# A change to a kernel

A Trainium2 kernel in raw Bass. Each change is traced through the code before it is run; then its result is given, and at the end why.

## The inputs

From the reference program:

~~~python
D_MODEL = 1024
BATCH = 1
SEQ = 128
DEPTH = 1
DEC_BATCH = 1
DEC_SEQ = 256
PAST_LEN = 128
GRID_W = 64
EPS = 1e-6
GLA_HEADS = 4
GLA_DK = 64
GLA_DV = 128
GLA_GATE_RANK = 16
GLA_GATE_NORM = 16.0
GLA_CHUNK = 32
GLA_KEY_W = GLA_HEADS * GLA_DK
GLA_VAL_W = GLA_HEADS * GLA_DV
MLA_HEADS = 4
Q_LORA = 256
KV_LORA = 128
NOPE_DIM = 64
ROPE_DIM = 32
V_DIM = 128
QK_DIM = NOPE_DIM + ROPE_DIM
MLA_OUT_W = MLA_HEADS * V_DIM
ROPE_THETA = 10000.0
ATTN_BLOCK = 128
MIX_W = GLA_VAL_W + MLA_OUT_W
IN_WIDTHS = (GLA_KEY_W, GLA_KEY_W, GLA_VAL_W, GLA_VAL_W, GLA_GATE_RANK, GLA_GATE_RANK, Q_LORA, KV_LORA, ROPE_DIM)
D_IN = sum(IN_WIDTHS)
N_EXPERTS = 64
TOP_K = 8
N_GROUPS = 8
TOPK_GROUPS = 4
D_EXPERT = 256
ROUTED_SCALE = 2.5
MOE_BLOCK = 128
kernel_name = 'hybrid_gla_mla_moe_diffusion_step'
~~~

The reference program's inputs, by name, type and shape:

~~~text
x_prompt: float32 [1, 128, 1024]
x_sample: float32 [1, 256, 1024]
c: float32 [1, 1024]
state_gla_fwd: float32 [1, 1, 4, 64, 128]
state_gla_bwd: float32 [1, 1, 4, 64, 128]
cache_mla_ckv: float32 [1, 1, 128, 128]
cache_mla_krope: float32 [1, 1, 128, 32]
c_ctx: float32 [1024]
w_ada: float32 [1, 1024, 6144]
b_ada: float32 [1, 6144]
g_norm1: float32 [1, 1024]
g_norm2: float32 [1, 1024]
w_in: float32 [1, 1024, 1984]
w_gk_fwd: float32 [1, 16, 256]
b_gk_fwd: float32 [1, 256]
w_gk_bwd: float32 [1, 16, 256]
b_gk_bwd: float32 [1, 256]
g_gla_out: float32 [1, 128]
g_q_lora: float32 [1, 256]
w_uq: float32 [1, 256, 384]
g_kv_lora: float32 [1, 128]
w_ukv: float32 [1, 128, 768]
g_qk_q: float32 [1, 96]
g_qk_k: float32 [1, 96]
w_out: float32 [1, 1024, 1024]
w_router: float32 [1, 1024, 64]
b_router: float32 [1, 64]
w_exp_gate: float32 [1, 64, 1024, 256]
w_exp_up: float32 [1, 64, 1024, 256]
w_exp_down: float32 [1, 64, 256, 1024]
w_sh_gate: float32 [1, 1024, 256]
w_sh_up: float32 [1, 1024, 256]
w_sh_down: float32 [1, 256, 1024]
~~~

## The kernel

This version passes the check below. Parts that the changes do not touch are left out, as marked.

~~~python
from contextlib import ExitStack
import numpy as np
import concourse.bass as bass
from concourse import mybir
F32 = mybir.dt.float32
F32R = mybir.dt.float32r
BF16 = mybir.dt.bfloat16
I32 = mybir.dt.int32
ALU = mybir.AluOpType
ACT = mybir.ActivationFunctionType
AX = mybir.AxisListType
P = 128
# ... lines 13 to 15 left out
TOK = NT * P
EPS = 1e-6
GH, GDK, GDV = 4, 64, 128
MH, NOPE, ROPE, VD = 4, 64, 32, 128
QK = NOPE + ROPE
# ... lines 21 to 38 left out
def shape_constants():
    i = np.arange(P)
    ident = np.eye(P, dtype=np.float32)
    before = (i[:, None] <= i[None, :]).astype(np.float32)
    after = (i[:, None] >= i[None, :]).astype(np.float32)
# ... lines 44 to 46 left out
    pos = np.arange(2 * P)
    ang = np.stack([(pos // GRID_W)[:, None] * freq, (pos % GRID_W)[:, None] * freq], 1)
# ... lines 49 to 64 left out
    step = np.broadcast_to(SLOT * np.arange(TOK // SLOT), (P, TOK // SLOT))
    four = np.broadcast_to(4 * np.arange(NOVER // 4), (P, NOVER // 4))
    token = np.broadcast_to((TOK - np.arange(TOK)).astype(np.float32), (P, TOK))
    mine = (i[:, None] // QTR == (np.arange(2 * QPU) % QPU)[None, :]).astype(np.float32)
    number = TOK - i[:, None] - P * np.arange(NT)[None, :]
# ... lines 70 to 74 left out
for _n, _w in (("ident", P), ("before", P), ("after", P), ("strict", P), ("cos", 2 * ROPE), ("sin", 2 * ROPE),
               ("slot", PAIR), ("earlier", NG * NG), ("ones", P), ("token", TOK), ("mine", 2 * QPU), ("number", NT),
               ("over", NOVER), ("percol", 1), ("minus", NE), ("rankof", QMAIN), ("qoff", QMAIN + QOVER),
               ("step", TOK // SLOT), ("four", NOVER // 4)):
# ... lines 79 to 86 left out
for _n, _w in (("g_gla_out", GDV), ("g_q_lora", QL), ("g_kv_lora", KL), ("g_qk_q", QK), ("g_qk_k", QK), ("b_router", NE)):
# ... lines 88 to 94 left out
def build(nc, A, O):
    ctx = ExitStack()
    with ctx:
# ... lines 98 to 105 left out
        prob = at("prob", 10, [P, MH, TOK])
        cqT = at("cqT", 16, [P, 2, TOK])
        ckvnT = at("ckvnT", 19, [P, 4 * P])
        hT = at("hT", 22, [P, NC, TOK])
        probT = at("probT", 22, [P, MH, NT, P])
        prob0 = at("prob0", 28, [P, MH, P])
        prob0T = at("prob0T", 30, [P, MH, P])
# ... lines 113 to 116 left out
        key = at("key", 58.875, [P, 4, MH, QK])
        qry = at("qry", 64.875, [P, NT, MH, QK])
        keyT = at("keyT", 69.375, [QK, MH, 4 * P])
        qryT = at("qryT", 77.375, [QK, MH, TOK])
# ... lines 121 to 130 left out
        decay_p = at("decay_p", 94, [P, 4, TOK])
        decay_m = at("decay_m", 100, [P, 4, TOK])
        kend = at("kend", 106, [P, 4, 2, P])
        kendT = at("kendT", 110, [P, 4, 2, P])
        attn = at("attn", 114, [P, 2, 2, 2, P])
        state0 = at("state0", 118, [P, 2, 2, GDV])
        state1 = at("state1", 120, [P, 4, 2, GDV])
        ada1 = at("ada1", 156, [P, NC, 2, 512])
        ada2 = [at("ada2a", 156, [P, 2 * D]), at("ada2b", 179, [P, 2 * D])]
        w_uq = at("w_uq", 164, [P, 2, MH * QK])
# ... lines 141 to 145 left out
        qkT = at("qkT", 199, [P, 4, TOK])
# ... lines 147 to 149 left out
        sq2 = at("sq2", 34, [P, 4 * MH * QK])
# ... lines 151 to 185 left out
        lrT = at("lrT", 7.5, [32, TOK])
# ... lines 187 to 191 left out
        nmax, psum_p, rden = sm(NT, MH), sm(NT, MH), sm(NT, MH)
        gsm = sm(3, 12)
        gex = sm(3, 12)
        gtot = sm(2, NT)
        gqs = at("gqs", 9.0, [P, QK])
# ... lines 197 to 203 stand in the diff
        S = {n: sem(n) for n in names}
        ada1_in = [sem(f"ada1_in{k}") for k in range(NC)]
        ada2_in = [sem(f"ada2_in{k}") for k in range(2)]
        gt1 = at("gt1", 164, [P, 2, D])
        add2 = at("add2", 172, [P, 2, D])
# ... lines 209 to 214 left out
        h2T = at("h2T", 62, [P, NC, TOK])
# ... lines 216 to 235 left out
        place = at("place", 193, [P, 2, TOK], F32R)
# ... lines 237 to 247 left out
        h2_dram = nc.dram_tensor("h2_spill", [TOK, D], F32, kind="Internal").ap()
# ... lines 249 to 270 left out
        cmpc = rtile(TOK // SLOT)
# ... lines 272 to 294 left out
        misc = (["lrT"] + [f"z{k}" for k in range(4)] + ["ckvT", "cqT0", "cqT1"]
                + [f"kv{t}{n}" for t in range(4) for n in range(2)] + [f"qm{t}" for t in range(NT)]
                + [f"keyT{h}" for h in range(MH)] + [f"qryT{h}" for h in range(MH)]
                + ["A00", "A01", "kendT0", "kendT1", "U0", "U1", "p0T", "o0"] + [f"p1T{h}" for h in range(MH)]
                + ["A10", "A11", "pv0", "pv1", "o1", "mT00", "mT01"] + [f"p2T{h}" for h in range(MH)]
# ... lines 300 to 305 stand in the diff
        wo = [f"wo{t}{n}" for t in range(NT) for n in range(2)] + [f"sg{t}" for t in range(NT)]
        wo_no = {n: k for k, n in enumerate(wo)}
        hr = [f"{n}{t}{x}" for t in range(NT) for n, x in (("h", 0), ("h", 1), ("r", ""))] \
            + [f"sa{t}" for t in range(NT)] + [f"sd{t}{n}" for t in range(NT) for n in range(2)]
        hr_no = {n: k for k, n in enumerate(hr)}
        NADA = 16
        def mbank(n, w=512):
            return ps[:, 5 + misc_no[n] % 3, 0:w]
# ... lines 314 to 323 left out
        def _(sp):
            def load(dst, src, s, n=16):
                sp.dma_start(dst, src).then_inc(S[s], n)
            load(keep[:], A["c_keep"], "consts_in")
            load(x_sb[:, 0, :], A["x_prompt"][0], "x_in")
            load(x_sb[:, 1:3, :], A["x_sample"][0].rearrange("(t p) d -> p t d", p=P), "x_in")
            load(cols[:, 0:44], A["c_cols"], "cols_in")
            w_ada = rows_pc(A["w_ada"][0], 6 * D)
            w_in = A["w_in"][0].rearrange("(c p) n -> p c n", p=P)
            low, high = slice(0, NC // 2), slice(NC // 2, NC)
            for h in range(2):
                for c in range(NC):
                    if h:
                        sp.wait_ge(S["ada1_used"], c + 1)
# ... lines 338 to 344 left out
            load(tconst[:], A["c_trunk"], "consts_in")
            load(rows[:], A["c_rows"].partition_broadcast(P), "consts_in")
            load(wgk[:], A["c_wgk"], "consts_in")
            load(krope[:, 3, :], A["cache_mla_krope"][0, 0], "cache_in")
            load(ckvn[:, 3, :], A["cache_mla_ckv"][0, 0], "cache_in")
            load(w_v[:], w_in[:, :, 512:1024], "w_v_in")
            load(w_g[:], w_in[:, :, 1024:1536], "w_g_in")
            sp.wait_ge(S["ada1_used"], 2 * NC)
            load(w_uq[:], A["w_uq"][0].rearrange("(p c) n -> p c n", c=2), "w_u_in")
            load(w_ukv[:], A["w_ukv"][0], "w_u_in")
            bias = A["b_ada"][0:1, 2 * D:].rearrange("a (j n m) -> a j n m", n=4, m=512)
# ... lines 356 to 358 left out
            for n in range(2):
                load(g2m[32 * n:32 * n + 2], A["g_norm2"][0:1, n * 512:(n + 1) * 512].partition_broadcast(2), "brow_in")
            for k in range(NADA):
# ... lines 362 to 365 left out
                if k == 7:
                    sp.wait_ge(S["proj_done"], proj_no["qk3"] + 1)
                    load(state0[:, 0], A["state_gla_fwd"][0, 0].rearrange("(b h) k v -> (h k) b v", h=2), "state_in")
                    load(state0[:, 1], A["state_gla_bwd"][0, 0].rearrange("(b h) k v -> (h k) b v", h=2), "state_in")
                    sp.wait_ge(S["ckv_ready"], 1)
# ... lines 371 to 373 left out
            load(w_out[:], rows_pc(A["w_out"][0], D), "w_out_in")
# ... lines 375 to 379 left out
            sp.wait_ge(S["out_done"], 32)
            load(x1[:, 0, :], A["x_prompt"][0], "x10_in")
            sp.wait_ge(S["mod_out"], 16 * 8)
            for s in range(2):
                load(gt1[:, s], mod_dram[0, s:s + 1].partition_broadcast(P), "gt1_in")
# ... lines 385 to 391 stand in the diff
            sp.dma_start(x1[:, 1:3, :], A["x_sample"][0].rearrange("(t p) d -> p t d", p=P)).then_inc(S["x1_in"], 16)
            sp.wait_ge(S["misc_done"], misc_no["o2"] + 1)
            sp.wait_ge(S["out_done"], 64)
            sp.dma_start(w_router[:], rows_pc(A["w_router"][0], NE)).then_inc(S["w_router_in"], 16)
            for s in range(2):
# ... lines 397 to 405 left out
            def gate_of(e):
                return A["w_exp_gate"][0, e].rearrange("(p c) n -> p c n", c=NC)
            def up_of(e):
                return A["w_exp_up"][0, e].rearrange("(p c) n -> p c n", c=NC)
            def down_of(e):
                return A["w_exp_down"][0, e].rearrange("(p c) n -> p c n", c=2)
# ... lines 412 to 414 left out
            sp.dma_start(w_shgu[:, 0], rows_pc(A["w_sh_gate"][0], DE)).then_inc(S["shgu_in"], 16)
            sp.dma_start(w_shgu[:, 1], rows_pc(A["w_sh_up"][0], DE)).then_inc(S["shgu_in"], 16)
            sp.dma_start(late[:], A["c_late"]).then_inc(S["late_in"], 16)
# ... lines 418 to 421 left out
            sp.dma_start(w_shd[:], A["w_sh_down"][0].rearrange("(p c) n -> p c n", c=2)).then_inc(S["shd_in"], 16)
# ... lines 423 to 449 left out
        @block.tensor
        def _(pe):
            def mm(out, l, r, first, last):
                return nc.tensor.matmul(out, l, r, start=first, stop=last)
# ... lines 454 to 460 stand in the diff
                if k >= 4:
                    pe.wait_ge(S["proj_sb"], k - 3)
                return pbank(n)
            ada_next = [0]
# ... lines 465 to 479 left out
            def ada1_piece(h, c):
# ... lines 481 to 485 left out
                last.then_inc(S["ada1_used"], 1)
# ... lines 487 to 502 left out
            def qk_rows(k, cs=range(NC)):
                if cs[0] == 0 and k:
                    pe.wait_ge(S["lr_sb"], NT)
                o = (open_proj(f"qk{k}") if cs[0] == 0 else pbank(f"qk{k}"))[:, 0:TOK]
# ... lines 507 to 549 left out
            for k in range(4):
                qk_rows(k, second if k == 0 else range(NC))
                if k == 0:
                    pe.wait_ge(S["lr_sb"], NT)
                    o = open_misc("lrT")
                    for t in range(NT):
                        last = nc.tensor.transpose(o[0:32, t * P:(t + 1) * P], lrM[:, t, :], ident)
                    last.then_inc(S["misc_done"], 1)
# ... lines 558 to 564 stand in the diff
                        mm(o[:, 0:TOK], wgk[:, g // 2, g % 2, :], lrT[:], True, True).then_inc(S["misc_done"], 1)
                    pe.wait_ge(S["ckv_ready"], 1)
                    pe.wait_ge(S["cache_in"], 32)
                    o = open_misc("ckvT")
                    for t in range(4):
                        last = nc.tensor.transpose(o[:, t * P:(t + 1) * P], ckvn[:, t, :], ident)
                    last.then_inc(S["misc_done"], 1)
                    pe.wait_ge(S["cqn_ready"], 1)
                    for c in range(2):
                        o = open_misc(f"cqT{c}")
                        for t in range(NT):
                            last = nc.tensor.transpose(o[:, t * P:(t + 1) * P], mla[:, t, c:QL:2], ident)
                        last.then_inc(S["misc_done"], 1)
                    ada()
            pe.wait_ge(S["w_v_in"], 16)
# ... lines 580 to 592 stand in the diff
                    last = mm(o[:, 0:MH * QK], cqT[:, c, t * P:(t + 1) * P], w_uq[:, c, :], c == 0, c == 1)
                last.then_inc(S["misc_done"], 1)
            ada()
            for t in (1, 2):
                token_rows(f"v{t}", t, w_v)
# ... lines 598 to 603 left out
            for h in range(MH):
                o = open_misc(f"keyT{h}")
                for t in range(4):
                    last = nc.tensor.transpose(o[0:QK, t * P:(t + 1) * P], key[:, t, h, :], ident)
                last.then_inc(S["misc_done"], 1)
            pe.wait_ge(S["qry_ready"], 1)
            for h in range(MH):
                o = open_misc(f"qryT{h}")
                for t in range(NT):
                    last = nc.tensor.transpose(o[0:QK, t * P:(t + 1) * P], qry[:, t, h, :], ident)
# ... lines 614 to 620 stand in the diff
            last.then_inc(S["proj_done"], 1)
            def scores(t):
                for h in range(MH):
                    o = open_proj(f"s{t}{h}")
                    mm(o[:, 0:TOK], qryT[:, h, t * P:(t + 1) * P], keyT[:, h, P:], True, True).then_inc(S["proj_done"], 1)
            def gla_scores(t):
                o = [open_misc(f"A{t}{par}") for par in range(2)]
# ... lines 628 to 630 left out
                        for par in range(2):
                            r = slice(par * GDK, (par + 1) * GDK)
                            last[par] = mm(o[par][:, (hh * 2 + d) * P:(hh * 2 + d + 1) * P],
                                           decay_m[r, d * 2 + hh, t * P:(t + 1) * P],
                                           decay_p[r, d * 2 + hh, t * P:(t + 1) * P], True, True)
# ... lines 636 to 642 stand in the diff
                for h in range(GH):
                    oh = o[:, h * GDV:(h + 1) * GDV]
                    for d in range(2):
                        last = mm(oh, attn[:, h % 2, h // 2, d, :], v_sb[:, t, h * GDV:(h + 1) * GDV], d == 0, not t and d == 1)
                    if t:
                        for d in range(2):
                            last = mm(oh, decay_p[:, d * 2 + h // 2, t * P:(t + 1) * P], stateP[:, t - 1, d, h, :], False, d == 1)
                last.then_inc(S["misc_done"], 1)
            def prob_t(t):
                for h in range(MH):
                    o = open_misc(f"p{t}T{h}")
                    pe.wait_ge(S["prob_ready"], 4 + (t - 1) * MH + h + 1)
                    for k in range(NT):
# ... lines 656 to 662 stand in the diff
                        last = mm(o[:, h * VD:(h + 1) * VD], probT[:, h, k, :], val[:, 1 + k, h, :], k == 0, k == NT - 1)
                last.then_inc(S["misc_done"], 1)
            scores(1)
            pe.wait_ge(S["qe_ready"], 1)
            gla_scores(0)
            pe.wait_ge(S["kend_ready"], 1)
            for n in range(2):
                o = open_misc(f"kendT{n}")
# ... lines 671 to 677 stand in the diff
                for m in range(2):
                    k = 2 * n + m
                    for h in range(GH):
                        r = h % 2 * GDK
                        last = mm(o[r:r + GDK, (m * 2 + h // 2) * GDV:(m * 2 + h // 2 + 1) * GDV],
                                  kendT[:, k, h // 2, r:r + GDK], v_sb[:, combos[k][1], h * GDV:(h + 1) * GDV], True, True)
                last.then_inc(S["misc_done"], 1)
            pe.wait_ge(S["prob_ready"], 4)
            o = open_misc("p0T")
            for h in range(MH):
                last = nc.tensor.transpose(o[:, h * P:(h + 1) * P], prob0[:, h, :], ident)
            last.then_inc(S["misc_done"], 1)
# ... lines 690 to 696 stand in the diff
            last.then_inc(S["misc_done"], 1)
            def mixed_t(t):
                pe.wait_ge(S["mix_done"], t + 1)
                for n in range(2):
                    o = open_misc(f"mT{t}{n}")
                    for c in range(4):
                        last = nc.tensor.transpose(o[:, c * P:(c + 1) * P], mixed[:, t, 4 * n + c::NC], ident)
                    last.then_inc(S["misc_done"], 1)
# ... lines 705 to 711 stand in the diff
                        pe.wait_ge(S["proj_sb"], proj_no["s21"] + 1)
                    else:
                        pe.wait_ge(S["wo_sb"], k - 2)
                o = wbank(f"wo{t}{n}")
                for c in cs:
# ... lines 717 to 800 left out
            o = open_misc("pos")
# ... lines 802 to 804 left out
            last.then_inc(S["misc_done"], 1)
            o = open_misc("key")
# ... lines 807 to 809 left out
            for t in range(NT):
                mm(o[0:NE, NE:NE + 2], maskb[:, t, :], countb, t == 0, False)
            mm(o[0:NE, NE:NE + 2], lc("minus")[0:1], ident[0:1, 0:2], False, True).then_inc(S["misc_done"], 1)
            shared_up(1, range(6, NC))
            pe.wait_ge(S["ownm_ready"], 1)
# ... lines 815 to 821 stand in the diff
                    pe.wait_ge(S["weight_ready"], NT)
                for t in range(NT):
                    last = nc.tensor.transpose(o[0:NE, t * P:(t + 1) * P], z[:, t, :], ident)
# ... lines 825 to 831 stand in the diff
                    last = mm(o[:, t * QMAIN:(t + 1) * QMAIN], z[0:NE, t, :], ownm[0:NE], True, True)
                last.then_inc(S["misc_done"], 1)
            pe.wait_ge(S["cnt_sb"], 1)
            o = open_misc("start")
            mm(o[0:NE, 0:1], strict[0:NE, 0:NE], ntile[0:NE], True, True).then_inc(S["misc_done"], 1)
# ... lines 837 to 844 left out
            o = open_misc("overR")
            mm(o[0:1, 0:NOVER], lc("percol")[0:NE], owner[0:NE], True, True)
            mm(o[0:1, NOVER:NOVER + 1], ntile[0:NE], ones[0:NE, 0:1], True, True).then_inc(S["misc_done"], 1)
# ... lines 848 to 853 left out
            last.then_inc(S["misc_done"], 1)
            o = open_misc("overK")
# ... lines 856 to 858 left out
            last.then_inc(S["misc_done"], 1)
# ... lines 860 to 911 left out
                    last.then_inc(S["scat_done"], 1)
            def scaled(k, unit, opens):
                n, t = last_order[k]
                return mm(ps[:, last_bank[k], :], place[:, unit, t * P:(t + 1) * P].bitcast(F32),
                          yscaled[:, min(t, 1), n * 512:(n + 1) * 512], opens, not opens)
# ... lines 917 to 923 stand in the diff
                pe.wait_ge(xg_in[half], 16)
                for n in range(2):
                    tokens_t(half, n)
            pe.wait_ge(S["hr_sb"], len(hr))
            n_pairs = pe.value_load(jobs[0:1, NJOB:NJOB + 1], min_val=NMAIN // 2, max_val=NUNIT // 2)
# ... lines 929 to 976 left out
        def _(act):
# ... lines 978 to 983 left out
            def root(v, t, r):
                roots[0] += 1
                act.wait_ge(S["rn_in"], roots[0])
                own(nc.scalar.activation(t, v, ACT.Ln))
                nc.scalar.activation(r, t, ACT.Exp, scale=-0.5).then_inc(S["rn_out"], 1)
            def take(n, out, w=512, rowsn=P, scale=None):
                act.wait_ge(S["proj_done"], proj_no[n] + 1)
                i = pbank(n, w)[0:rowsn]
                if scale is None:
                    nc.scalar.copy(out, i).then_inc(S["proj_sb"], 1)
                else:
                    nc.scalar.mul(out, i, scale).then_inc(S["proj_sb"], 1)
# ... lines 996 to 1002 left out
            act.sem_inc(S["rn_ln"], 1)
            root(v1, t1, r1)
            for c in range(NC):
                act.wait_ge(S["xT_done"], c + 1)
                nc.scalar.copy(hT[:, c, :], ps[:, 4 + c % 4, 0:TOK]).then_inc(S["xT_sb"], 1)
            for t in range(NT):
                act.wait_ge(S["proj_done"], proj_no[f"mla{t}"] + 1)
                nc.scalar.copy(lrM[:, t, :], pbank(f"mla{t}")[:, 0:32]).then_inc(S["lr_sb"], 1)
                nc.scalar.copy(mla[:, t, :], pbank(f"mla{t}")[:, 32:448]).then_inc(S["proj_sb"], 1)
            act.wait_ge(S["proj_sb"], NT)
            for t in range(NT):
                own(nc.scalar.activation(sq[:, 0:QL], mla[:, t, 0:QL], ACT.Square, accum_out=ss2[:, 0, t:t + 1]))
                own(nc.scalar.activation(sq[:, 0:KL], mla[:, t, QL:QL + KL], ACT.Square, accum_out=ss2[:, 1, t:t + 1]))
            act.sem_inc(S["rn_ln"], 1)
# ... lines 1017 to 1023 stand in the diff
            for k in range(2, 4):
                take(f"qk{k}", qkT[:, k, :], TOK)
            act.wait_ge(S["gate_d"], 1)
            nc.scalar.activation(gex, gsm, ACT.Exp, scale=1.0 / GATE_NORM).then_inc(S["decay_ready"], 1)
# ... lines 1028 to 1030 left out
            take("v0", v_sb[:, 0, :])
            root(vk, tk, rk)
            take("v1", v_sb[:, 1, :])
            root(vq, tq, rq)
            take("v2", v_sb[:, 2, :])
# ... lines 1036 to 1038 left out
            nc.scalar.preload_act_table_set("natural_log_exp_and_others")
            act.wait_ge(S["max_ready"], 1)
            for h in range(MH):
                i = nc.scalar.activation(prob0[:, h, :], pbank("s0")[:, h * P:(h + 1) * P], ACT.Exp,
                                         bias=nmax[:, 0, h:h + 1], accum_out=psum_p[:, 0, h:h + 1])
# ... lines 1044 to 1053 stand in the diff
                        .then_inc(S["prob_ready"], 1)
                    act.wait_ge(S["prob_ready"], MH + (t - 1) * MH + h + 1)
                    act.sem_inc(S["proj_sb"], 1)
                root(vo[:, t - 1], to[:, t - 1], ro[:, t - 1])
            root(vo[:, 2], to[:, 2], ro[:, 2])
            def norm2(t):
                if t == 2:
                    act.wait_ge(S["x1_half"], 1)
                    nc.scalar.activation(sq3[:, 0:512], x1[:, t, 0:512], ACT.Square, accum_out=ssa).then_inc(S["sq_half"], 1)
                h = slice(512 if t == 2 else 0, D)
                act.wait_ge(S["x1_ready"], t + 1)
# ... lines 1065 to 1067 left out
            def h2_take(t):
                for n in range(1 if t == 2 else 2):
                    act.wait_ge(S["hr_done"], hr_no[f"h{t}{n}"] + 1)
                    nc.scalar.copy(h2T[:, 4 * n:4 * n + 4, t * P:(t + 1) * P],
# ... lines 1072 to 1082 left out
            def shared_turned(t):
                act.wait_ge(S["hr_done"], hr_no[f"sa{t}"] + 1)
                nc.scalar.copy(sh_aT[t][:].rearrange("p f j -> p (f j)"), hbank(f"sa{t}", 2 * P)).then_inc(S["hr_sb"], 1)
            def shared_out(t):
                act.wait_ge(S["h2_out"], 16 * NT)
                for n in range(2):
                    act.wait_ge(S["hr_done"], hr_no[f"sd{t}{n}"] + 1)
                    nc.scalar.copy(acc[:, t, n * 512:(n + 1) * 512], hbank(f"sd{t}{n}")).then_inc(S["hr_sb"], 1)
# ... lines 1091 to 1116 left out
            def take_turned(p, half):
# ... lines 1118 to 1120 left out
                nc.scalar.copy(ast[:].rearrange("p f s -> p (f s)"), ps[:, 3, 0:2 * P]).then_inc(S["ast_ready"], 1)
            def high_y(p, half):
                u = 2 * p + half
                act.wait_ge(S["scat_done"], 6 * u + 6)
                for n in range(2):
                    act.wait_ge(S["y_done"], 2 * u + n + 3)
                    nc.scalar.copy(ys[:, 0, n * 512:(n + 1) * 512], ps[:, 1 + n, :]).then_inc(S["yh_done"], 1)
            def tokens(p, half):
                act.wait_ge(S["xt_done"], 4 * p + 2 * half + 1)
                nc.scalar.copy(xs[:, 0:4, half * P:(half + 1) * P], ps[:, 4 + 2 * half, :].rearrange("p (c s) -> p c s", c=4))\
# ... lines 1131 to 1152 left out
        def _(dve):
# ... lines 1154 to 1160 left out
            def root(v, t, r, last=None):
                roots[0] += 1
                dve.wait_ge(S["rn_out"], roots[0])
# ... lines 1164 to 1167 left out
            def take(n):
                dve.wait_ge(S["misc_done"], misc_no[n] + 1)
                return mbank(n)
            def freed(i):
                i.then_inc(S["misc_sb"], 1)
# ... lines 1173 to 1184 left out
            V.memset(ps[:, 4, TOK:], 0.0)
# ... lines 1186 to 1190 left out
            dve.wait_ge(S["rn_ln"], 1)
            V.tensor_scalar(v1, ss1, 1.0 / D, EPS, ALU.mult, ALU.add).then_inc(S["rn_in"], 1)
# ... lines 1193 to 1196 left out
            for h in range(2):
                dve.wait_ge(S["ada1_used"], NC * (h + 1))
# ... lines 1199 to 1209 left out
                for c in range(a, b):
                    dve.wait_ge(S["xT_sb"], c + 1)
                    for s, x, y in ((0, 0, P), (1, P, TOK)):
# ... lines 1213 to 1215 left out
            dve.wait_ge(S["rn_ln"], 2)
            own(V.tensor_scalar(v2[:, 0, :], ss2[:, 0, :], 1.0 / QL, EPS, ALU.mult, ALU.add))
            V.tensor_scalar(v2[:, 1, :], ss2[:, 1, :], 1.0 / KL, EPS, ALU.mult, ALU.add).then_inc(S["rn_in"], 1)
            dve.wait_ge(S["rn_in"], 2)
            i = take("lrT")
            freed(V.tensor_copy(lrT[:], i[0:32, 0:TOK]))
# ... lines 1222 to 1226 left out
            last.then_inc(S["ckv_ready"], 1)
# ... lines 1228 to 1230 left out
            last.then_inc(S["cqn_ready"], 1)
            dve.wait_ge(S["proj_done"], proj_no["mla2"] + 1)
            for k in range(4):
                i = take(f"z{k}")
                freed(V.tensor_scalar(decay_m[:, k, :], i[:, 0:TOK], gkcol[:, k:k + 1], None, ALU.add))
            i = take("ckvT")
            freed(V.tensor_copy(ckvnT[:], i))
            for c in range(2):
                i = take(f"cqT{c}")
                freed(V.tensor_copy(cqT[:, c, :], i[:, 0:TOK]))
            own(V.tensor_scalar(gqs[:], row("g_qk_q"), QK ** -0.5, None, ALU.mult))
            dve.wait_ge(S["gate_l"], 1)
# ... lines 1243 to 1251 left out
            V.tensor_copy(gsm[:, 2, :].unsqueeze(2), seg_p[:, :, P - 1:P]).then_inc(S["gate_e"], 1)
            dve.wait_ge(S["gate_e"], 1)
# ... lines 1254 to 1259 left out
            V.tensor_tensor(seg_m, seg_p, seg_p[:, :, mid:mid + 1].to_broadcast([P, 12, P]), ALU.subtract)\
                .then_inc(S["gate_d"], 1)
            for t in range(4):
                for n in range(2):
                    i = take(f"kv{t}{n}")[:, 0:384].rearrange("p (h w) -> p h w", w=NOPE + VD)
                    V.tensor_copy(key[:, t, 2 * n:2 * n + 2, 0:NOPE], i[:, :, 0:NOPE])
                    freed(V.tensor_copy(val[:, t, 2 * n:2 * n + 2, :], i[:, :, NOPE:]))
            for t in range(NT):
                i = take(f"qm{t}")
                freed(V.tensor_copy(qry[:, t].rearrange("p h w -> p (h w)"), i[:, 0:MH * QK]))
# ... lines 1270 to 1276 left out
            def qk_norm(z, n, ss, v, t, r, gain, first):
                w = z[:].rearrange("p t h w -> p (t h) w")
                q = sq2[:, 0:n * MH * QK].rearrange("p (a w) -> p a w", w=QK)
                own(V.tensor_tensor(q, w, w, ALU.mult))
                own(V.tensor_reduce(ss.rearrange("p t h -> p (t h)"), q, AX.X, ALU.add))
                V.tensor_scalar(v, ss, 1.0 / QK, EPS, ALU.mult, ALU.add).then_inc(S["rn_in"], 1)
                root(v, t, r)
                own(V.tensor_tensor(w, w, r.rearrange("p t h -> p (t h)").unsqueeze(2).to_broadcast([P, n * MH, QK]), ALU.mult))
                own(V.tensor_tensor(w, w, gain.unsqueeze(1).to_broadcast([P, n * MH, QK]), ALU.mult))
# ... lines 1286 to 1296 left out
                                               s[:, :, half, :].unsqueeze(1).to_broadcast([P, MH, 2, ROPE // 4]), ALU.mult)
                    own(last)
                    own(V.tensor_tensor(rot, a, b, ALU.add))
            dve.wait_ge(S["krope_ready"], 1)
            qk_norm(key, 4, ssk, vk, tk, rk, row("g_qk_k"), True)
# ... lines 1302 to 1307 stand in the diff
                    last = V.tensor_scalar(kend[:, k, b, :], decay_m[:, d * 2 + b, t * P:(t + 1) * P],
                                           gex[:, 1, d * 6 + b * 3 + t:d * 6 + b * 3 + t + 1], None, ALU.mult)
            last.then_inc(S["kend_ready"], 1)
            def g(kind, d, b, t):
                k = d * 6 + b * 3 + t
                return gex[:, kind, k:k + 1]
            dve.wait_ge(S["state_in"], 32)
            dve.wait_ge(S["zero_ready"], 1)
            for d in range(2):
                near = 1 if d == 0 else 2
                for b in range(2):
                    for hh in range(2):
# ... lines 1320 to 1331 stand in the diff
                .then_inc(S["max_ready"], 1)
            def maxima(t, heads=range(MH)):
                for h in heads:
                    dve.wait_ge(S["proj_done"], proj_no[f"s{t}{h}"] + 1)
                    V.tensor_reduce(nmax[:, t, h:h + 1], pbank(f"s{t}{h}", TOK), AX.X, ALU.max, negate=True)\
                        .then_inc(S["max_ready"], 1)
            def gla_masks(t):
                if t:
                    dve.wait_ge(S["misc_done"], misc_no[f"o{t - 1}"] + 1)
                m = tc("before")[:, 0:1]
                for par in range(2):
                    i = take(f"A{t}{par}").rearrange("p (a d j) -> p a d j", a=2, d=2)
                    masks = tconst[:, TCW["before"][0]:TCW["before"][0] + 2 * P].rearrange("p (d j) -> p d j", d=2)
                    freed(V.tensor_tensor(attn[:, par], i, masks.unsqueeze(1).to_broadcast([P, 2, 2, P]), ALU.mult))
            def gla_take(t):
                i = take(f"o{t}")
                freed(V.tensor_copy(mixed[:, t, 0:512], i))
            def prob_take(t):
                if t == 2:
                    dve.wait_ge(S["misc_done"], misc_no["pv1"] + 1)
                for h in range(MH):
                    i = take(f"p{t}T{h}")
                    freed(V.tensor_copy(probT[:, h].rearrange("p k q -> p (k q)"), i[:, 0:TOK]))
            def pv_take(t):
                dve.wait_ge(S["prob_ready"], MH + t * MH)
                own(V.reciprocal(rden[:, t, :], psum_p[:, t, :]))
                i = take(f"pv{t}").rearrange("p (h w) -> p h w", h=MH)
# ... lines 1359 to 1372 stand in the diff
            def mixed_take(t):
                for n in range(2):
                    i = take(f"mT{t}{n}").rearrange("p (c j) -> p c j", c=4)
# ... lines 1376 to 1392 stand in the diff
                    own(V.scalar_tensor_tensor(state1[:, 2 + d, b, :], state0[:, d, b, :], g(2, d, b, near), state1[:, 2 + d, b, :],
                                               ALU.mult, ALU.add))
                    for hh in range(2):
                        r = slice(hh * GDK, (hh + 1) * GDK)
                        last = V.tensor_scalar(stateP[r, far - 1, d, 2 * b + hh, :], state1[r, 2 + d, b, :], g(0, d, b, far)[r], None, ALU.mult)
# ... lines 1398 to 1434 left out
            def norm2(t):
# ... lines 1436 to 1441 left out
                V.tensor_scalar(v3[:, t:t + 1], ss3[:, t:t + 1], 1.0 / D, va if t == 2 else EPS, ALU.mult, ALU.add).then_inc(S["rn_in"], 1)
# ... lines 1443 to 1525 left out
                V.tensor_tensor(sh_a[t][:], wbank(f"sg{t}")[:, DE:], sh_sil[:], ALU.mult).then_inc(S["wo_sb"], 1)
                dve.wait_ge(S["wo_sb"], wo_no[f"sg{t}"] + 1)
                dve.sem_inc(S["sh_a_ready"], 1)
            i = take("pos")
            freed(V.scalar_tensor_tensor(posp, i[:, 0:NT * NE].rearrange("p (t e) -> p t e", t=NT), 1.0, picked, ALU.add, ALU.mult))
# ... lines 1531 to 1543 stand in the diff
            freed(V.tensor_copy(poT[0:NE].rearrange("p t j -> p (t j)"), i[0:NE, 0:TOK]))
            i = take("tabG")
            freed(V.tensor_copy(gaT[0:NE].rearrange("p t j -> p (t j)"), i[0:NE, 0:TOK]))
            V.tensor_scalar(wide[0:NE], rank[0:NE], float(WIDE), float(QTR), ALU.is_lt, ALU.mult)
            own(V.tensor_scalar(narrow[0:NE], rank[0:NE], float(NE - WIDE), float(QTR), ALU.is_ge, ALU.mult))
# ... lines 1549 to 1554 left out
            i = take("tabJ")
            off = lc("qoff").unsqueeze(1)
            freed(V.scalar_tensor_tensor(posq[:, :, 0:QMAIN], i[:, 0:NT * QMAIN].rearrange("p (t j) -> p t j", t=NT), -1.0,
                                         off[:, :, 0:QMAIN].to_broadcast([P, NT, QMAIN]), ALU.add, ALU.subtract))
            def gates(i, a, b):
                i = i[:, 0:NT * (b - a) * QPU].rearrange("p (t u j) -> p t u j", t=NT, j=QPU)
                own(V.tensor_copy(gmov[:, :, a:b, 0:QPU], i))
                freed(V.tensor_tensor(gmov[:, :, a:b, QPU:2 * QPU], i, gmov[:].bitcast(F32)[:, :, a:b, 0:QPU], ALU.subtract))
            V.memset(gmov[:, :, 0:NUNIT, 2 * QPU + 1:].bitcast(F32), 0.0)
            V.tensor_copy(gmov[:, :, 0:NUNIT, 2 * QPU:2 * QPU + 1], number.unsqueeze(2).unsqueeze(3).to_broadcast([P, NT, NUNIT, 1]))
            gates(take("tabK"), 0, NMAIN)
# ... lines 1566 to 1570 left out
            def gate_slots(p):
                dve.wait_ge(S["gates_done"], p + 1)
                o = ps[:, 2 if isinstance(p, int) else 3, PAIR:PAIR + 2 * GCOL].rearrange("p (k g) -> p k g", k=2)
                V.tensor_scalar(slot_row[:].unsqueeze(2), o[:, :, 2 * QPU:2 * QPU + 1], -1.0, float(TOK), ALU.mult, ALU.add).then_inc(S["row_ready"], 1)
                V.tensor_copy(next_slots[:, 0:2].unsqueeze(2), o[:, :, 2 * QPU:2 * QPU + 1])
# ... lines 1576 to 1588 stand in the diff
            own(V.tensor_scalar(owner2[0:NE], ov, end[0:NE], None, ALU.is_lt))
            own(V.tensor_tensor(owner[0:NE], owner[0:NE], owner2[0:NE], ALU.mult))
            own(V.tensor_scalar(offs[0:NE], ov, base[0:NE], -float(SLOT), ALU.subtract, ALU.mult))
            V.scalar_tensor_tensor(offs[0:NE], offs[0:NE], cap[0:NE], owner[0:NE], ALU.subtract, ALU.mult).then_inc(S["owner_ready"], 1)
# ... lines 1593 to 1599 stand in the diff
            i = take("overJ")
            V.memset(posq[:, :, QMAIN + QOVER:], -1.0)
            freed(V.scalar_tensor_tensor(posq[:, :, QMAIN:QMAIN + QOVER], i[:, 0:NT * QOVER].rearrange("p (t j) -> p t j", t=NT), -1.0,
# ... lines 1603 to 1611 stand in the diff
                dve.wait_ge(S["next_ready"], p + 1)
                V.tensor_copy(slots, next_slots).then_inc(S["slots_done"], 1)
                dve.wait_ge(S["slots_done"], p + 1)
            def places(k):
                V.tensor_scalar(place[:, k, :], token, gtok[:, k:k + 1], None, ALU.is_equal).then_inc(S["place_ready"], 1)
# ... lines 1617 to 1698 left out
        def _(pool):
            G = nc.gpsimd
            pool.wait_ge(S["ada1_used"], 2 * NC)
# ... lines 1702 to 1708 left out
            for t in range(4):
                i = G.tensor_copy(key[:, t, :, NOPE:], krope[:, t, :].unsqueeze(1).to_broadcast([P, MH, ROPE]))
# ... lines 1711 to 1720 left out
            def gather(p):
                pool.wait_ge(S["row_ready"], p + 1)
                pool.sem_inc(S["row_taken"], 1)
                for half in range(2):
                    G.indirect_dma_start(xg[:, half], None, h2_dram, bass.IndirectOffsetOnAxis(ap=slot_row[:, half:half + 1], axis=0),
                                         bounds_check=TOK - 1, oob_is_err=False)\
# ... lines 1727 to 1742 left out
def kernel(**inputs):
# ... lines 1744 to 1766 left out
    A = {n: nc.dram_tensor(f"in_{n}", v.shape, _mybir.dt.from_np(v.dtype), kind="ExternalInput").ap()
         for n, v in arrays.items()}
    O = {n: nc.dram_tensor(f"out_{n}", s, _mybir.dt.float32, kind="ExternalOutput").ap() for n, s in _OUTS}
    build(nc, A, O)
    r = _run(nc, [{f"in_{n}": v for n, v in arrays.items()}], core_ids=[0])
    return tuple(r.results[0][f"out_{n}"] for n, _ in _OUTS)
~~~

## The check

Each version is built for the chip and then run in the instruction-level simulator with its race detector on. The run must end, and the outputs must be finite and agree with the reference within bounds. A version can fail by a data race, a semaphore race, a deadlock, NaN or inf, wrong values, a read of memory that it has not written, or a refusal by the build. The simulator fills memory that was never written with NaN and refuses most reads of bytes that still belong to an earlier tile. The race detector takes semaphore waits and drains, with what follows from them, as order. Queue order serves between TensorE's matmuls and transposes, except in the row-tile case below; on another engine it does not order a compute instruction's write after an earlier compute instruction's read, whatever the distance. It also counts as data races, when nothing orders them, two engines on one PSUM bank and 32-partition quadrant, reads included; two matmuls from different row tiles of one tiling mode into one bank and quadrant; and two Pool instructions in which different Q7 cores both read or both write the same 16 partitions, the cores being counted from each operand's start partition. A wait on an engine's compute instruction covers its earlier compute instructions. Most reads of SBUF or PSUM bytes last written under another tensor's name are refused, padding included.

## Change 1, to the kernel above

~~~diff
--- before.py
+++ after.py
@@ -197,7 +197,7 @@
         ps = ctx.enter_context(nc.psum_tensor("ps", [P, 8, 512], F32))
         names = ("consts_in x_in cols_in w_mla_in w_qk_in w_v_in w_g_in w_u_in cache_in state_in brow_in bank0_zero modrow_zero "
                  "w_out_in silu_ready mod1_sb modT_done xn_ready h_ready xT_done xT_sb proj_done proj_sb "
-                 "ada1_used misc_done misc_sb rn_in rn_ln rn_out cqn_ready ckv_ready gate_e gate_l gate_d "
+                 "ada1_used misc_done misc_sb misc_act rn_in rn_ln rn_out cqn_ready ckv_ready gate_e gate_l gate_d "
                  "decay_ready qe_ready kend_ready smp_ready krope_ready key_ready qry_ready max_ready prob_ready "
                  "silu_g mix_ready ada2_done ada2_sb dve_chain act_chain pool_chain out_done zero_ready w_mla2_in w_qk2_in mod_cols mod_out gt1_in nm_in x10_in wo_done wo_sb hr_done hr_sb "
                  "mix_done lr_sb").split()
@@ -300,6 +300,11 @@
                 + ["A20", "A21", "pv2", "mT10", "mT11", "o2", "mT20", "mT21"]
                 + ["pos", "key", "tabR", "tabP", "tabG", "tabJ", "tabK", "start", "overR", "overJ", "overK"])
         misc_no = {n: k for k, n in enumerate(misc)}
+        act_misc = ("kendT0", "kendT1", "U0", "U1", "p0T")
+        freed_no, freed_all = {}, 0
+        for n in misc:
+            freed_all += n not in act_misc
+            freed_no[n] = freed_all
         proj = ([f"mla{t}" for t in range(NT)] + [f"qk{k}" for k in range(4)] + [f"v{t}" for t in range(NT)]
                 + [f"g{t}" for t in range(NT)] + ["s0"] + [f"s{t}{h}" for t in (1, 2) for h in range(MH)])
         proj_no = {n: k for k, n in enumerate(proj)}
@@ -385,7 +390,7 @@
             for s in range(2):
                 load(add2[:, s], mod_dram[1, s:s + 1].partition_broadcast(P), "nm_in")
                 load(mul2[s][:], mod_dram[2, s:s + 1].partition_broadcast(P), "nm_in")
-            sp.wait_ge(S["misc_sb"], misc_no["U1"] + 1)
+            sp.wait_ge(S["misc_act"], 4)
             for d, name in ((0, "new_fwd"), (1, "new_bwd")):
                 sp.dma_start(O[name][0, 0].rearrange("(b h) k v -> (h k) b v", h=2), state1[:, d]).then_inc(S["out_done"], 16)
             sp.wait_ge(S["misc_done"], misc_no["pv2"] + 1)
@@ -454,7 +459,10 @@
             def open_misc(n):
                 k = misc_no[n]
                 if k >= 3:
-                    pe.wait_ge(S["misc_sb"], k - 2)
+                    if misc[k - 3] in act_misc:
+                        pe.wait_ge(S["misc_act"], act_misc.index(misc[k - 3]) + 1)
+                    else:
+                        pe.wait_ge(S["misc_sb"], freed_no[misc[k - 3]])
                 return mbank(n)
             def open_proj(n):
                 k = proj_no[n]
@@ -558,7 +566,7 @@
                 if k > 1:
                     ada()
                 if k == 1:
-                    pe.wait_ge(S["misc_sb"], misc_no["lrT"] + 1)
+                    pe.wait_ge(S["misc_sb"], freed_no["lrT"])
                     pe.wait_ge(S["consts_in"], 64)
                     for g in range(4):
                         o = open_misc(f"z{g}")
@@ -580,13 +588,13 @@
             token_rows("v0", 0, w_v)
             ada(2)
             pe.wait_ge(S["w_u_in"], 32)
-            pe.wait_ge(S["misc_sb"], misc_no["ckvT"] + 1)
+            pe.wait_ge(S["misc_sb"], freed_no["ckvT"])
             for t in range(4):
                 for n in range(2):
                     o = open_misc(f"kv{t}{n}")
                     mm(o[:, 0:384], ckvnT[:, t * P:(t + 1) * P], w_ukv[:, n * 384:(n + 1) * 384], True, True)\
                         .then_inc(S["misc_done"], 1)
-            pe.wait_ge(S["misc_sb"], misc_no["cqT1"] + 1)
+            pe.wait_ge(S["misc_sb"], freed_no["cqT1"])
             for t in range(NT):
                 o = open_misc(f"qm{t}")
                 for c in range(2):
@@ -614,7 +622,7 @@
                 last.then_inc(S["misc_done"], 1)
             ada(2)
             token_rows("g2", 2, w_g)
-            pe.wait_ge(S["misc_sb"], misc_no["qryT3"] + 1)
+            pe.wait_ge(S["misc_sb"], freed_no["qryT3"])
             o = open_proj("s0")
             for h in range(MH):
                 last = mm(o[:, h * P:(h + 1) * P], qryT[:, h, 0:P], keyT[:, h, 0:P], True, True)
@@ -636,7 +644,7 @@
                 for par in range(2):
                     last[par].then_inc(S["misc_done"], 1)
             def gla_out(t):
-                pe.wait_ge(S["misc_sb"], misc_no[f"A{t}1"] + 1)
+                pe.wait_ge(S["misc_sb"], freed_no[f"A{t}1"])
                 if t:
                     pe.wait_ge(S["smp_ready"], 2)
                 o = open_misc(f"o{t}")
@@ -656,7 +664,7 @@
                         last = nc.tensor.transpose(o[:, k * P:(k + 1) * P], prob[:, h, k * P:(k + 1) * P], ident)
                     last.then_inc(S["misc_done"], 1)
             def prob_v(t):
-                pe.wait_ge(S["misc_sb"], misc_no[f"p{t}T3"] + 1)
+                pe.wait_ge(S["misc_sb"], freed_no[f"p{t}T3"])
                 o = open_misc(f"pv{t}")
                 for h in range(MH):
                     for k in range(NT):
@@ -671,7 +679,7 @@
                 for m in range(4):
                     last = nc.tensor.transpose(o[:, m * P:(m + 1) * P], kend[:, 2 * n + m // 2, m % 2, :], ident)
                 last.then_inc(S["misc_done"], 1)
-            pe.wait_ge(S["misc_sb"], misc_no["kendT1"] + 1)
+            pe.wait_ge(S["misc_act"], 2)
             pe.wait_ge(S["proj_sb"], proj_no["v2"] + 1)
             for n in range(2):
                 o = open_misc(f"U{n}")
@@ -690,7 +698,7 @@
             gla_out(0)
             prob_t(1)
             gla_scores(1)
-            pe.wait_ge(S["misc_sb"], misc_no["p0T"] + 1)
+            pe.wait_ge(S["misc_act"], 5)
             o = open_misc("pv0")
             for h in range(MH):
                 last = mm(o[:, h * VD:(h + 1) * VD], prob0T[:, h, :], val[:, 0, h, :], True, True)
@@ -705,7 +713,7 @@
             def out_half(t, n, cs=range(NC)):
                 k = wo_no[f"wo{t}{n}"]
                 if cs[0] == 0:
-                    pe.wait_ge(S["misc_sb"], misc_no[f"mT{t}1"] + 1)
+                    pe.wait_ge(S["misc_sb"], freed_no[f"mT{t}1"])
                     if k == 0:
                         pe.wait_ge(S["ada2_sb"], 2)
                     elif k < 3:
@@ -815,7 +823,7 @@
             o = open_misc("tabR")
             mm(o[0:1, 0:NE].rearrange("p (u j) -> p u j", j=2), lc("percol")[0:NE],
                ownm[0:NE].rearrange("e (u q) -> e u q", q=QPU)[:, :, 0::QPU - 1], True, True).then_inc(S["misc_done"], 1)
-            pe.wait_ge(S["misc_sb"], misc_no["pos"] + 1)
+            pe.wait_ge(S["misc_sb"], freed_no["pos"])
             for n, z in (("tabP", posp), ("tabG", weight)):
                 o = open_misc(n)
                 if n == "tabG":
@@ -825,7 +833,7 @@
                 last.then_inc(S["misc_done"], 1)
             shared_turn(0)
             shared_up(2, range(3))
-            pe.wait_ge(S["misc_sb"], misc_no["tabG"] + 1)
+            pe.wait_ge(S["misc_sb"], freed_no["tabG"])
             for n, z in (("tabJ", poT), ("tabK", gaT)):
                 o = open_misc(n)
                 for t in range(NT):
@@ -917,7 +925,7 @@
             shared_down(2)
             pe.wait_ge(S["tables_ready"], 1)
             pe.wait_ge(S["wo_sb"], len(wo))
-            pe.wait_ge(S["misc_sb"], len(misc))
+            pe.wait_ge(S["misc_sb"], freed_all)
             pe.sem_inc(S["turned"], 1)
             pe.sem_inc(S["y_done"], 2)
             for half in range(2):
@@ -1017,7 +1025,7 @@
             root(v2, t2, r2)
             for k in range(2):
                 take(f"qk{k}", qkT[:, k, :], TOK, P, GDK ** -0.5)
-            act.wait_ge(S["misc_sb"], misc_no["z3"] + 1)
+            act.wait_ge(S["misc_sb"], freed_no["z3"])
             own(nc.scalar.activation(decay_p[:], decay_m[:], ACT.Abs))
             own(nc.scalar.activation(decay_p[:], decay_p[:], ACT.Exp, scale=-1.0))
             nc.scalar.activation(decay_p[:], decay_p[:], ACT.Ln, bias=1.0).then_inc(S["gate_l"], 1)
@@ -1044,10 +1052,19 @@
                 i.then_inc(S["prob_ready"], 1)
             act.wait_ge(S["prob_ready"], MH)
             act.sem_inc(S["proj_sb"], 1)
+            def gla_copy(n, out):
+                act.wait_ge(S["misc_done"], misc_no[n] + 1)
+                nc.scalar.copy(out, mbank(n)).then_inc(S["misc_act"], 1)
             for t in (1, 2):
                 if t == 2:
+                    for n in range(2):
+                        gla_copy(f"U{n}", state1[:, 2 * n:2 * n + 2].rearrange("p k b j -> p (k b j)"))
+                    gla_copy("p0T", prob0T[:].rearrange("p h q -> p (h q)"))
                     act.wait_ge(S["misc_done"], misc_no["p1T3"] + 1)
                 for h in range(MH):
+                    if t == 1 and h == 3:
+                        for n in range(2):
+                            gla_copy(f"kendT{n}", kendT[:, 2 * n:2 * n + 2].rearrange("p k b j -> p (k b j)"))
                     act.wait_ge(S["max_ready"], 1 + (t - 1) * MH + h + 1)
                     nc.scalar.activation(prob[:, h, :], pbank(f"s{t}{h}", TOK), ACT.Exp,
                                          bias=nmax[:, t, h:h + 1], accum_out=psum_p[:, t, h:h + 1])\
@@ -1302,6 +1319,12 @@
             dve.sem_inc(S["key_ready"], 1)
             qk_norm(qry, NT, ssq, vq, tq, rq, gqs[:], False)
             dve.sem_inc(S["qry_ready"], 1)
+            for h in range(MH):
+                i = take(f"keyT{h}")
+                freed(V.tensor_copy(keyT[:, h, :], i[0:QK, :]))
+            for h in range(MH):
+                i = take(f"qryT{h}")
+                freed(V.tensor_copy(qryT[:, h, :], i[0:QK, 0:TOK]))
             dve.wait_ge(S["qe_ready"], 1)
             for k, (d, t) in enumerate(combos):
                 for b in range(2):
@@ -1320,12 +1343,6 @@
                         r = slice(hh * GDK, (hh + 1) * GDK)
                         last = V.tensor_scalar(stateP[r, near - 1, d, 2 * b + hh, :], state0[r, d, b, :], g(0, d, b, near)[r], None, ALU.mult)
             own(last)
-            for h in range(MH):
-                i = take(f"keyT{h}")
-                freed(V.tensor_copy(keyT[:, h, :], i[0:QK, :]))
-            for h in range(MH):
-                i = take(f"qryT{h}")
-                freed(V.tensor_copy(qryT[:, h, :], i[0:QK, 0:TOK]))
             mod_rows(1)
             dve.wait_ge(S["proj_done"], proj_no["s0"] + 1)
             V.tensor_reduce(nmax[:, 0, :], pbank("s0").rearrange("p (h k) -> p h k", h=MH), AX.X, ALU.max, negate=True)\
@@ -1359,14 +1376,14 @@
                 freed(V.tensor_tensor(mixed[:, t, 512:].rearrange("p (h w) -> p h w", h=MH), i,
                                       rden[:, t, :].unsqueeze(2).to_broadcast([P, MH, VD]), ALU.mult))
             def mix_a(t):
-                dve.wait_ge(S["misc_sb"], misc_no[f"o{t}"] + 1)
+                dve.wait_ge(S["misc_sb"], freed_no[f"o{t}"])
                 own(V.tensor_tensor(osq[:], mixed[:, t, 0:512], mixed[:, t, 0:512], ALU.mult))
                 own(V.tensor_reduce(sso[:, t, :], osq[:].rearrange("p (h w) -> p h w", h=GH), AX.X, ALU.add))
                 V.tensor_scalar(vo[:, t], sso[:, t], 1.0 / GDV, EPS, ALU.mult, ALU.add).then_inc(S["rn_in"], 1)
             def mix_b(t):
                 root(vo[:, t], to[:, t], ro[:, t])
                 dve.wait_ge(S["mix_ready"], t + 1)
-                dve.wait_ge(S["misc_sb"], misc_no[f"pv{t}"] + 1)
+                dve.wait_ge(S["misc_sb"], freed_no[f"pv{t}"])
                 og = mixed[:, t, 0:512].rearrange("p (h w) -> p h w", h=GH)
                 own(V.tensor_tensor(og, og, ro[:, t, :].unsqueeze(2).to_broadcast([P, GH, GDV]), ALU.mult))
                 V.tensor_tensor(mixed[:, t, 0:512], mixed[:, t, 0:512], g_sb[:, t, :], ALU.mult).then_inc(S["mix_done"], 1)
@@ -1376,17 +1393,9 @@
                     freed(V.tensor_copy(mixedT[:, 4 * n:4 * n + 4, t % 2 * P:(t % 2 + 1) * P], i))
             maxima(1)
             gla_masks(0)
-            for n in range(2):
-                i = take(f"kendT{n}")
-                freed(V.tensor_copy(kendT[:, 2 * n:2 * n + 2].rearrange("p k b j -> p (k b j)"), i))
-            for n in range(2):
-                i = take(f"U{n}")
-                freed(V.tensor_copy(state1[:, 2 * n:2 * n + 2].rearrange("p k b j -> p (k b j)"), i))
-            i = take("p0T")
-            freed(V.tensor_copy(prob0T[:].rearrange("p h q -> p (h q)"), i))
             gla_take(0)
             prob_take(1)
-            dve.wait_ge(S["misc_sb"], misc_no["U1"] + 1)
+            dve.wait_ge(S["misc_act"], 4)
             def far_state(d):
                 near, far = (1, 2) if d == 0 else (2, 1)
                 for b in range(2):
@@ -1531,13 +1540,13 @@
             i = take("key")
             own(V.tensor_copy(ncol[0:NE], i[0:NE, NE:NE + 2]))
             freed(V.tensor_scalar(kcmp[0:NE], i[0:NE, 0:NE], ncol[0:NE, 0:1], None, ALU.is_gt))
-            dve.wait_ge(S["misc_sb"], misc_no["key"] + 1)
+            dve.wait_ge(S["misc_sb"], freed_no["key"])
             own(V.tensor_reduce(rank[0:NE], kcmp[0:NE], AX.X, ALU.add))
             V.tensor_scalar(ownm[0:NE], lc("rankof")[0:NE], rank[0:NE], None, ALU.is_equal).then_inc(S["ownm_ready"], 1)
             weights(2, NT)
             i = take("tabR")
             freed(V.tensor_copy(jobs[0:1, 0:NE], i[0:1, 0:NE]))
-            dve.wait_ge(S["misc_sb"], misc_no["tabR"] + 1)
+            dve.wait_ge(S["misc_sb"], freed_no["tabR"])
             dve.sem_inc(S["jobs_ready"], 1)
             shared_act(0)
             i = take("tabP")
@@ -1576,13 +1585,13 @@
                 V.tensor_tensor(gtmp, o[:, :, 0:2 * QPU], mine.unsqueeze(1).to_broadcast([P, 2, 2 * QPU]), ALU.mult).then_inc(S["gtmp_ready"], 1)
                 dve.wait_ge(S["gtmp_ready"], p + 1)
                 V.tensor_reduce(next_slots[:, 2:4], gtmp, AX.X, ALU.add).then_inc(S["next_ready"], 1)
-            dve.wait_ge(S["misc_sb"], misc_no["tabK"] + 1)
+            dve.wait_ge(S["misc_sb"], freed_no["tabK"])
             picks(0)
             gate_slots(0)
             shared_act(2)
             i = take("start")
             freed(V.tensor_copy(base[0:NE], i[0:NE, 0:1]))
-            dve.wait_ge(S["misc_sb"], misc_no["start"] + 1)
+            dve.wait_ge(S["misc_sb"], freed_no["start"])
             ov = lc("over")[0:NE]
             own(V.tensor_tensor(end[0:NE], base[0:NE], ntile[0:NE], ALU.add))
             own(V.tensor_scalar(owner[0:NE], ov, base[0:NE], None, ALU.is_ge))
@@ -1593,7 +1602,7 @@
             i = take("overR")
             own(V.tensor_copy(jobs[0:1, NE:NJOB], i[0:1, 0:NOVER]))
             freed(V.tensor_scalar(pcmp[0:1], lc("four")[0:1], i[0:1, NOVER:NOVER + 1], None, ALU.is_lt))
-            dve.wait_ge(S["misc_sb"], misc_no["overR"] + 1)
+            dve.wait_ge(S["misc_sb"], freed_no["overR"])
             own(V.tensor_reduce(pcount[0:1], pcmp[0:1], AX.X, ALU.add))
             own(V.tensor_scalar(jobs[0:1, NJOB:NJOB + 1], pcount[0:1], float(NMAIN // 2), None, ALU.add))
             own(V.tensor_scalar(jobs[0:1, NJOB + 1:NJOB + 2], pcount[0:1], float(NMAIN // 2 - 1), None, ALU.add))
@@ -1603,9 +1612,9 @@
                                          off[:, :, QMAIN:].to_broadcast([P, NT, QOVER]), ALU.add, ALU.subtract))
             V.memset(gmov[:, :, NUNIT:, :].bitcast(F32), 0.0)
             gates(take("overK"), NMAIN, NUNIT)
-            dve.wait_ge(S["misc_sb"], misc_no["overK"] + 1)
+            dve.wait_ge(S["misc_sb"], freed_no["overK"])
             dve.sem_inc(S["tables_ready"], 1)
-            dve.wait_ge(S["misc_sb"], len(misc))
+            dve.wait_ge(S["misc_sb"], freed_all)
             dve.sem_inc(S["shared_done"], 1)
             V.memset(place[:].bitcast(F32), 0.0).then_inc(S["zeroed"], 1)
             def take_slots(p):
~~~

### Trace

1. Hunks in order.
- New semaphore `misc_act`.
- `act_misc` = kendT0, kendT1, U0, U1, p0T; `freed_no[n]` counts only the names freed on `misc_sb`; `freed_all` is their total.
- SP: the `state1` store waits `misc_act >= 4`.
- `open_misc`: waits `misc_act` or `misc_sb` according to who frees `misc[k-3]`.
- PE, ACT, DVE waits `misc_no[x]+1` become `freed_no[x]`; `len(misc)` becomes `freed_all`.
- PE: U matmuls wait `misc_act >= 2`, pv0 waits `misc_act >= 5`.
- ACT: `gla_copy` copies banks 5 to 7 into `kendT` (at t=1, h=3), `state1` and `prob0T` (start of t=2).
- DVE: `keyT`/`qryT` copies move ahead of the `qe_ready` wait, `kend` and `stateP`.
- DVE: five copies removed; `far_state` waits `misc_act >= 4`.

2. Numbering. lrT 0, z 1-4, ckvT 5, cqT 6-7, kv 8-15, qm 16-18 (NT=3), keyT 19-22, qryT 23-26, A00 27, A01 28, kendT0 29, kendT1 30, U0 31, U1 32, p0T 33, o0 34, p1T 35-38, A10 39, A11 40, pv0 41. Bank is `5 + k % 3`: A00 5, A01 6, kendT0 7, kendT1 5, U0 6, U1 7, p0T 5, o0 6, p1T0 7, p1T1 5. `freed_no` is k+1 up to A01 (29), then k-4 from o0 (30) on. DVE still frees in list order with five names skipped, so o0 gives 30, p1T3 34, overK `freed_all`. ACT increments in the order kendT0, kendT1, U0, U1, p0T, values 1 to 5, matching `act_misc.index + 1`.

3. Bank reuse by `open_misc`.
- kendT0 (bank 7) waits `misc_sb >= 27`, qryT3.
- kendT1 (bank 5) waits 28, the A00 mask.
- U0 (bank 6) waits 29, A01.
- U1 (bank 7) waits `misc_act >= 1`; p0T (bank 5) waits 2; o0 (bank 6) waits 3; p1T0 waits 4; p1T1 waits 5; p1T2 (bank 6) waits `misc_sb >= 30`.
Each bank has one reader, and the next writer waits for it. ACT's score reads use `pbank`, as before.

4. Cycle among waits? ACT at h=3 waits `misc_done >= 30`, then 31. PE needs `scores(1)` done, `gla_scores(0)`, `kend_ready` and `misc_sb >= 28`. `s13` opens on `proj_sb >= k-3`, the s0 release (proj index s0 13, s13 17, value 14), given before ACT's loop. DVE runs `maxima(1)`, needing only `proj_done`, then `gla_masks(0)`. No dependence on the fourth exp. After the loop for t=1, ACT runs `root(vo[:, 0])`... which needs tracing: `root(vo[:, t - 1], ...)` sits inside the `for t` loop after the heads.

5. That root, at t=1. `act.wait_ge(S["rn_in"], roots[0])`. ACT roots so far: v1, v2, vk, vq, so this is root 5 and needs `rn_in >= 5`. DVE increments `rn_in` for v1 (1), v2 (2), `qk_norm(key)` (3), `qk_norm(qry)` (4). The fifth comes from `mix_a(t)`: `V.tensor_scalar(vo[:, t], ...).then_inc(S["rn_in"], 1)`, behind `dve.wait_ge(S["misc_sb"], freed_no[f"o{t}"])`. So it is `mix_a(0)`, which needs `gla_take(0)`, which needs `misc_done >= 35` (o0).

6. Is the root really inside the loop? The printed lines: `.then_inc(S["prob_ready"], 1)` at 24 spaces, `act.wait_ge(S["prob_ready"], ...)` and `act.sem_inc(S["proj_sb"], 1)` at 20 spaces inside `for h`, `root(vo[:, t - 1], to[:, t - 1], ro[:, t - 1])` at 16 spaces inside `for t`, then `root(vo[:, 2], ...)` at 12. It uses `t - 1`, so it runs once per t: `vo[:, 0]` after t=1's heads, before the `if t == 2` block.

7. What o0 needs on PE. `gla_out(0)` calls `open_misc("o0")`, k=34, `misc[31]` = U0, so `pe.wait_ge(S["misc_act"], 3)`. The third increment is `gla_copy("U0", ...)`, inside `if t == 2:`, which ACT reaches only after root 5 has passed its wait.

8. The chain with values.
- ACT stands at `rn_in >= 5`, with `misc_act` = 2.
- `rn_in` is 4; the fifth increment needs `mix_a(0)`, after `misc_sb >= 30`.
- DVE, after `gla_masks(0)`, stands in `gla_take(0)` at `misc_done >= 35`, with `misc_sb` = 29.
- PE has issued U0, U1 and p0T (`misc_done` = 34) and stands at `misc_act >= 3`.
- Only ACT increments `misc_act`, and its next increment is behind the root.
Could another `rn_in` increment break it? DVE's lines from `qry_ready` to `gla_take(0)` are printed: the copies, `kend`, `stateP`, `mod_rows(1)`, the s0 maximum, `maxima(1)`, `gla_masks(0)`. The body of `mod_rows` and ACT lines 1028 to 1030 and 1036 to 1038 are left out. An extra root pair there would shift both counts alike, since the root on `vo[:, 0]` reads what `mix_a(0)` writes and the passing code orders it only by `rn_in`. The call of `mix_a(0)` is left out, but its own first line waits for the o0 release wherever it stands. The remaining printed increment, in DVE's `norm2`, matches ACT's later section. The cycle ACT → DVE → PE → ACT is closed.

9. Why the old code had no cycle: U0 was freed by DVE right after `gla_masks(0)`, so o0 never depended on ACT past `prob_ready >= 4`.

10. Races met before the stall? ACT's write of `kendT` follows `misc_done >= 30`, which follows `kend_ready` on PE. The earlier owner of those bytes (offset 110) is not printed; PE's kendT transposes come after DVE's work through `kend_ready` and `misc_sb >= 27`, and lines between that and the old copy position do not name that region in print. The copy reads a full bank, 4 × 128 columns written by four transposes, into a [P, 512] view; ScalarE may read PSUM and fp32 is legal.

11. Moved `keyT`/`qryT` copies. They now precede `dve.wait_ge(S["qe_ready"], 1)`, `state_in` and `zero_ready`. `keyT` at 69.375 and `qryT` at 77.375 lie apart from `decay_p` (94) and `kend` (106) as printed; aliases in lines 113 to 130 are left out. Each copy waits `misc_done` for its transposes, which follow PE's earlier matmuls. PE's transposes need `key_ready`/`qry_ready`, given just above, and PE waits for `kend_ready` only after qryT3. Lines 598 to 603 and `token_rows("g2")` are partly left out; nothing printed makes the transposes wait on `kend` or `stateP`.

12. Later places, never reached: `state1` readers wait `misc_act >= 4`, pv0 waits 5, `act.wait_ge(S["misc_done"], p1T3 + 1)` follows the copies. These counts agree with step 2.

13. Weighing. The counts and bank handovers are consistent, and no earlier race is shown by the printed lines. The cycle of step 8 holds on every schedule: ACT on `rn_in`, DVE on `misc_done >= 35`, PE on `misc_act >= 3`. The run is expected to stop there as a deadlock.

Verdict before the run: it deadlocks (chance of passing: 3 in 100).

### Result

The version deadlocked.

~~~text
DeadlockException: Deadlock detected!
simulate(): machine quiescent with 54 timeline(s) still parked — deadlock:
  core 0 I-2390: parked on SemWait { wait: SyncWait { sync_type: semaphore, id: 127, ant_name: Some("rn_in"), wait_mode: sem_ge_imm, wait_value: Some(5), wait_reg: None }, receive_overhead_ns: 8 }
  core 0 I-257: parked on SemWait { wait: SyncWait { sync_type: semaphore, id: 126, ant_name: Some("misc_act"), wait_mode: sem_ge_imm, wait_value: Some(4), wait_reg: None }, receive_overhead_ns: 0 }
  core 0 I-2925: parked on SemWait { wait: SyncWait { sync_type: semaphore, id: 124, ant_name: Some("misc_done"), wait_mode: sem_ge_imm, wait_value: Some(35), wait_reg: None }, receive_overhead_ns: 7 }
[cut]
~~~

## Trying a fix

Step 8's cycle: `rn_in` 5 is ACT's `root(vo[:, 0])`, `misc_done` 35 DVE's o0; `misc_act` 4 is SP's store; PE's wait for 3 is cut. The U and p0T copies must precede that root, with p0T first needed by p1T1 in `prob_t(1)`.

~~~diff
--- before.py
+++ after.py
@@ -1058,7 +1058,4 @@
             for t in (1, 2):
                 if t == 2:
-                    for n in range(2):
-                        gla_copy(f"U{n}", state1[:, 2 * n:2 * n + 2].rearrange("p k b j -> p (k b j)"))
-                    gla_copy("p0T", prob0T[:].rearrange("p h q -> p (h q)"))
                     act.wait_ge(S["misc_done"], misc_no["p1T3"] + 1)
                 for h in range(MH):
@@ -1072,4 +1069,8 @@
                     act.wait_ge(S["prob_ready"], MH + (t - 1) * MH + h + 1)
                     act.sem_inc(S["proj_sb"], 1)
+                if t == 1:
+                    for n in range(2):
+                        gla_copy(f"U{n}", state1[:, 2 * n:2 * n + 2].rearrange("p k b j -> p (k b j)"))
+                    gla_copy("p0T", prob0T[:].rearrange("p h q -> p (h q)"))
                 root(vo[:, t - 1], to[:, t - 1], ro[:, t - 1])
             root(vo[:, 2], to[:, 2], ro[:, 2])
~~~

After the fourth t=1 exp, ACT waits only for U0, U1 and p0T, which PE issues from `misc_act` 2, `misc_sb` 29 and `prob_ready` 4. Count 3 then opens o0, 4 opens p1T0 and 5 opens p1T1, so `mix_a(0)` can raise `rn_in` to 5. The order of `misc_act` is unchanged. A race or a further wait could still show: buffers that share bytes with `keyT`, `kendT` or `state1` in left-out lines were once guarded by DVE's old order. Chance of passing: 83 in 100.

The patched version passed the check.

The run confirms that the cycle is gone, and the check found no other fault behind it; the patched version was not run on a chip. The patch cures the fault and keeps the whole change. It gives up having ACT's root on `vo[:, 0]` ahead of the three copies. Moving that root behind the copies under `if t == 2:` would serve too. "ACT waits only for U0, U1 and p0T" is false: `prob_ready` and `rn_in` waits follow the fourth exp too.

## Why change 1 failed

The rule comes from the code: a wait is met only if the increments it counts do not stand behind that same wait, either in its own stream or through a chain of waits on other engines. In the original, VectorE freed U0 before `gla_take(0)`.

A chip would hang too (not run): the Trainium skill, "Debugging Trainium Hangs", lists unsatisfiable semaphore waits as a cause.

The trace in hindsight. Steps 5 to 8 decided it. The message settles step 8's doubt about an extra root in left-out lines.

Step 9 is wrong in "right after `gla_masks(0)`": in the original the two `kendT` copies stood between `gla_masks(0)` and the U0 copy. Step 12 lists the waits on `misc_act >= 4` as never reached, yet the message shows I-257 parked on that value.

Steps 10 and 11 left buffer aliases in left-out lines open. The patched version keeps the `kendT` copies and the moved `keyT`/`qryT` copies unchanged and passed, so the check found no race there.

To carry over. When PSUM evacuation copies move to another engine's stream, list every wait that stands ahead of the new position on that engine, helper calls at the end of a loop body included, and follow each back to see whether it needs the bank release that the moved copy gives.
